# A dedicated semaphore for the closing sum over expert rows, and re-wrapped semaphore declarations

A Trainium2 kernel in raw Bass, reviewed for correctness before it was run.

## The reference

~~~python
import math
import jax, jax.numpy as jnp
from jax import lax
import numpy as np
D_MODEL = 1024
BATCH = 1
SEQ = 512
DEPTH = 1
HEAD_DIM = 64
ATTN_GROUPS = ((128, 1), (512, 4), (2048, 16))
HEADS_PER_GROUP = 4
N_ATTN_HEADS = HEADS_PER_GROUP * len(ATTN_GROUPS)
ATTN_WIDTH = N_ATTN_HEADS * HEAD_DIM
ATTN_OUT_WIDTH = HEADS_PER_GROUP * HEAD_DIM
CONV_WIDTH = D_MODEL
CONV_K = 3
N_BUCKETS = 32
MAX_DISTANCE = 2048
N_EXPERTS = 32
TOP_K = 4
D_EXPERT = D_MODEL
SWIGLU_LIMIT = 7.0
SWIGLU_ALPHA = 1.702
MOE_BLOCK = 128
EPS = 1e-6
IN_SPLITS = (CONV_WIDTH, CONV_WIDTH, CONV_WIDTH, ATTN_WIDTH, ATTN_WIDTH, ATTN_WIDTH, D_MODEL, D_MODEL)
IN_WIDTH = sum(IN_SPLITS)
IN_CUTS = tuple(int(c) for c in np.cumsum(IN_SPLITS)[:-1])
kernel_name = "hybrid_gated_conv_dilated_attn_moe"
def rms_norm(x, g):
    xf = x.astype(jnp.float32)
    y = xf * lax.rsqrt(jnp.mean(xf * xf, axis=-1, keepdims=True) + EPS)
    return (y * g.astype(jnp.float32)).astype(x.dtype)
def t5_causal_bucket(dist):
    max_exact = N_BUCKETS // 2
    d = jnp.maximum(dist.astype(jnp.float32), 1.0)
    large = max_exact + (jnp.log(d / max_exact) / math.log(MAX_DISTANCE / max_exact)
                         * (N_BUCKETS - max_exact)).astype(jnp.int32)
    large = jnp.minimum(large, N_BUCKETS - 1)
    return jnp.where(dist < max_exact, dist, large)
def dilated_window_attention(q, k, v, rel_bias_g, window, dil):
    B, S, H, Dh = q.shape
    blk = window // dil
    L = -(-S // (dil * blk)) * blk
    pad = L * dil - S
    nblk = L // blk
    def to_blocks(t):
        t = jnp.pad(t, ((0, 0), (0, pad), (0, 0), (0, 0))).reshape(B, L, dil, H, Dh)
        return t.transpose(0, 2, 3, 1, 4).reshape(B, dil, H, nblk, blk, Dh)
    def with_prev(t):
        prev = jnp.pad(t, ((0, 0), (0, 0), (0, 0), (1, 0), (0, 0), (0, 0)))[:, :, :, :-1]
        return jnp.concatenate([prev, t], axis=4)
    qb = to_blocks(q)
    kw = with_prev(to_blocks(k))
    vw = with_prev(to_blocks(v))
    qi = jnp.arange(blk)[:, None]
    kj = jnp.arange(2 * blk)[None, :]
    delta = qi + blk - kj
    band = (delta >= 0) & (delta <= blk)
    valid = band[None] & ((jnp.arange(nblk)[:, None, None] > 0) | (kj[None] >= blk))
    bucket = t5_causal_bucket(jnp.clip(delta, 0, blk) * dil)
    bias = rel_bias_g[bucket].transpose(2, 0, 1).astype(jnp.float32)
    logits = jnp.einsum('brhnqd,brhnkd->brhnqk', qb, kw,
                        preferred_element_type=jnp.float32) * (Dh ** -0.5)
    logits = logits + bias[:, None]
    logits = jnp.where(valid, logits, -jnp.inf)
    m = jnp.max(logits, axis=-1, keepdims=True)
    p = jnp.exp(logits - m)
    s = jnp.sum(p, axis=-1, keepdims=True)
    o = jnp.einsum('brhnqk,brhnkd->brhnqd', p, vw.astype(jnp.float32)) / s
    lse = (m + jnp.log(s))[..., 0]
    o = o.reshape(B, dil, H, L, Dh).transpose(0, 3, 1, 2, 4).reshape(B, L * dil, H, Dh)[:, :S]
    lse = lse.reshape(B, dil, H, L).transpose(0, 3, 1, 2).reshape(B, L * dil, H)[:, :S]
    return o, lse
def token_mixer(h, w_in, q_norm_g, k_norm_g, rel_bias, conv_w, w_branch_conv, w_branch_attn, w_out):
    B, S, _ = h.shape
    proj = h @ w_in
    c_b, c_c, c_x, q, k, v, g_conv, g_attn = jnp.split(proj, IN_CUTS, axis=-1)
    u = c_c * c_x
    u = lax.conv_general_dilated(u, conv_w.reshape(CONV_K, 1, CONV_WIDTH).astype(u.dtype),
                                 window_strides=(1,), padding=[(CONV_K - 1, 0)],
                                 dimension_numbers=('NWC', 'WIO', 'NWC'),
                                 feature_group_count=CONV_WIDTH)
    y_conv = (c_b * u) @ w_branch_conv
    q = rms_norm(q.reshape(B, S, N_ATTN_HEADS, HEAD_DIM), q_norm_g)
    k = rms_norm(k.reshape(B, S, N_ATTN_HEADS, HEAD_DIM), k_norm_g)
    v = v.reshape(B, S, N_ATTN_HEADS, HEAD_DIM)
    outs, lses = [], []
    for gi, (window, dil) in enumerate(ATTN_GROUPS):
        hs = slice(gi * HEADS_PER_GROUP, (gi + 1) * HEADS_PER_GROUP)
        o_g, lse_g = dilated_window_attention(q[:, :, hs], k[:, :, hs], v[:, :, hs],
                                              rel_bias[:, hs], window, dil)
        outs.append(o_g)
        lses.append(lse_g)
    outs = jnp.stack(outs, axis=0)
    wts = jax.nn.softmax(jnp.stack(lses, axis=0), axis=0)
    o = jnp.sum(wts[..., None] * outs, axis=0).astype(h.dtype)
    y_attn = o.reshape(B, S, ATTN_OUT_WIDTH) @ w_branch_attn
    merged = jax.nn.sigmoid(g_conv) * y_conv + jax.nn.sigmoid(g_attn) * y_attn
    return merged @ w_out
def moe(h, w_router, b_router, w_gate_up, b_gate_up, w_down, b_down):
    B, S, D = h.shape
    T = B * S
    TK = T * TOP_K
    hf = h.reshape(T, D)
    logits = (hf @ w_router + b_router).astype(jnp.float32)
    top_vals, top_idx = lax.top_k(logits, TOP_K)
    gates = jax.nn.softmax(top_vals, axis=-1).astype(h.dtype)
    flat_e = top_idx.reshape(-1)
    flat_tok = jnp.arange(TK, dtype=jnp.int32) // TOP_K
    order = jnp.argsort(flat_e, stable=True)
    sorted_e = flat_e[order]
    sorted_tok = flat_tok[order]
    sorted_w = gates.reshape(-1)[order]
    counts = jax.ops.segment_sum(jnp.ones((TK,), jnp.int32), flat_e, num_segments=N_EXPERTS)
    start = jnp.cumsum(counts) - counts
    pcounts = (counts + MOE_BLOCK - 1) // MOE_BLOCK * MOE_BLOCK
    pend = jnp.cumsum(pcounts)
    poff = pend - pcounts
    dest = poff[sorted_e] + (jnp.arange(TK, dtype=jnp.int32) - start[sorted_e])
    p_max = TK + N_EXPERTS * MOE_BLOCK
    n_blocks = p_max // MOE_BLOCK
    row_tok = jnp.full((p_max,), T, jnp.int32).at[dest].set(sorted_tok)
    hp = jnp.concatenate([hf, jnp.zeros((1, D), hf.dtype)], axis=0)
    xs = hp[row_tok].reshape(n_blocks, MOE_BLOCK, D)
    block_e = jnp.clip(jnp.searchsorted(pend, jnp.arange(n_blocks) * MOE_BLOCK, side='right'),
                       0, N_EXPERTS - 1)
    def expert_block(args):
        xb, e = args
        gu = xb @ w_gate_up[e] + b_gate_up[e]
        gate, up = gu[:, :D_EXPERT], gu[:, D_EXPERT:]
        gate = jnp.minimum(gate, SWIGLU_LIMIT)
        up = jnp.clip(up, -SWIGLU_LIMIT, SWIGLU_LIMIT)
        act = (up + 1) * (gate * jax.nn.sigmoid(SWIGLU_ALPHA * gate))
        return act @ w_down[e] + b_down[e]
    ys = lax.map(expert_block, (xs, block_e)).reshape(p_max, D)
    y_assign = ys[dest] * sorted_w[:, None]
    out = jax.ops.segment_sum(y_assign, sorted_tok, num_segments=T)
    return out.reshape(B, S, D)
def setup_inputs(seed: int = 0) -> dict:
    key = jax.random.key(seed)
    ks = jax.random.split(key, 20)
    f32 = jnp.float32
    nrm = lambda k, shape, scale: jax.random.normal(k, shape, f32) * scale
    return {
        "x": nrm(ks[0], (BATCH, SEQ, D_MODEL), 1.0),
        "norm1_g": 1.0 + nrm(ks[1], (DEPTH, D_MODEL), 0.01),
        "w_in": nrm(ks[2], (DEPTH, D_MODEL, IN_WIDTH), D_MODEL ** -0.5),
        "q_norm_g": 1.0 + nrm(ks[3], (DEPTH, HEAD_DIM), 0.01),
        "k_norm_g": 1.0 + nrm(ks[4], (DEPTH, HEAD_DIM), 0.01),
        "rel_bias": nrm(ks[5], (N_BUCKETS, N_ATTN_HEADS), 0.1),
        "conv_w": nrm(ks[6], (DEPTH, CONV_K, CONV_WIDTH), CONV_K ** -0.5),
        "w_branch_conv": nrm(ks[7], (DEPTH, CONV_WIDTH, D_MODEL), CONV_WIDTH ** -0.5),
        "w_branch_attn": nrm(ks[8], (DEPTH, ATTN_OUT_WIDTH, D_MODEL), ATTN_OUT_WIDTH ** -0.5),
        "w_out": nrm(ks[9], (DEPTH, D_MODEL, D_MODEL), D_MODEL ** -0.5),
        "norm2_g": 1.0 + nrm(ks[10], (DEPTH, D_MODEL), 0.01),
        "w_router": nrm(ks[11], (DEPTH, D_MODEL, N_EXPERTS), D_MODEL ** -0.5),
        "b_router": nrm(ks[12], (DEPTH, N_EXPERTS), 0.01),
        "w_gate_up": nrm(ks[13], (DEPTH, N_EXPERTS, D_MODEL, 2 * D_EXPERT), D_MODEL ** -0.5),
        "b_gate_up": nrm(ks[14], (DEPTH, N_EXPERTS, 2 * D_EXPERT), 0.01),
        "w_down": nrm(ks[15], (DEPTH, N_EXPERTS, D_EXPERT, D_MODEL), D_EXPERT ** -0.5),
        "b_down": nrm(ks[16], (DEPTH, N_EXPERTS, D_MODEL), 0.01),
    }
def reference(x, norm1_g, w_in, q_norm_g, k_norm_g, rel_bias, conv_w, w_branch_conv,
              w_branch_attn, w_out, norm2_g, w_router, b_router, w_gate_up, b_gate_up,
              w_down, b_down):
    for l in range(DEPTH):
        h = rms_norm(x, norm1_g[l])
        x = x + token_mixer(h, w_in[l], q_norm_g[l], k_norm_g[l], rel_bias, conv_w[l],
                            w_branch_conv[l], w_branch_attn[l], w_out[l])
        h = rms_norm(x, norm2_g[l])
        x = x + moe(h, w_router[l], b_router[l], w_gate_up[l], b_gate_up[l],
                    w_down[l], b_down[l])
    return x
_drawn_inputs = setup_inputs
def setup_inputs(seed=0):
    import zlib
    import numpy as np
    out = dict(_drawn_inputs(seed))
    spreads = {}
    factors = {'q_norm_g': 6.342, 'k_norm_g': 8.0, 'rel_bias': 2.986, 'b_gate_up': 8.0, 'b_down': 8.0}
    for name, (base, spread) in spreads.items():
        noise = np.random.default_rng([zlib.crc32(name.encode()), seed]).standard_normal(out[name].shape)
        drawn = base * np.exp(spread * noise) if base else spread * noise
        out[name] = __import__('jax').numpy.asarray(drawn.astype(out[name].dtype))
    for name, factor in factors.items():
        out[name] = (out[name] * factor).astype(out[name].dtype)
    return out
~~~

## The kernel before

This version passed the check below.

Parts that the change does not touch are left out, as marked.

~~~python
import math
from contextlib import ExitStack
import numpy as np
import concourse.bass as bass
from concourse import mybir
F32 = mybir.dt.float32
F32R = mybir.dt.float32r
BF16 = mybir.dt.bfloat16
U32 = mybir.dt.uint32
ALU = mybir.AluOpType
ACT = mybir.ActivationFunctionType
AX = mybir.AxisListType
P = 128
D = 1024
S = 512
NB = S // P
KD = D // P
DH = 64
HPG = 4
NG = 3
NH = HPG * NG
QT = NH * DH // P
AW = NH * DH
NE = 32
TOPK = 4
LIMIT = 7.0
ALPHA = 1.702
EPS = 1e-6
BUCKETS = 32
WINDOWS = ((128, 1), (512, 4), (2048, 16))
MAXDIST = 2048
NEG = -1e30
NSH = 2 * NB - 1
VEC = 2 * P
MAXOVER = S * TOPK // (P + 1)
MAXBLK = NE + MAXOVER
NCOL = MAXBLK + 1
OUT_OF_RANGE = 1 << 14
RAW = 3
UN = 4
XRAW, XUN = 6, 8
CH = 2048
UH = CH // 2
AHEAD = 3
C_ID, C_TRI, C_BLK, C_ONE, C_IOTA = 0, 128, 256, 384, 512
C_TOK, C_TOK4, C_RMOD = 640, 644, 648
C_END = 649
# ... lines 48 to 87 left out
CHUNKS = weight_chunks()
NF = len(CHUNKS)
UF = 2 * NF
CPE = 12
UPE = 2 * CPE
IN_COL = {"cb": 0, "cc": D, "cx": 2 * D, "q": 3 * D, "k": 3 * D + AW, "v": 3 * D + 2 * AW,
# ... lines 94 to 123 left out
STEPS = front_steps()
# ... lines 125 to 144 left out
EVENTS = tile_events()
EV = {(kind, i): n for n, (kind, i, _, _) in enumerate(EVENTS)}
FREED = []
for _kind, _i, _bank, _eng in EVENTS:
    FREED.append((_eng, 1 + sum(e == _eng for e, _ in FREED)))
DONE = {}
# ... lines 151 to 153 left out
BEFORE = []
for _n, _e in enumerate(EVENTS):
    BEFORE.append(max((m for m in range(_n) if EVENTS[m][2] == _e[2]), default=None))
def hybrid_block(nc, x, norm1_g, w_in, q_norm_g, k_norm_g, rel_bias, conv_w, w_branch_conv,
# ... lines 158 to 160 left out
    with ctx:
        def sb(name, shape, dt=F32):
            return ctx.enter_context(nc.sbuf_tensor(name, shape, dt))
        def sem(name):
            return ctx.enter_context(nc.semaphore(name))
        vec_dram = nc.dram_tensor("toeplitz_vectors", (NH, (NSH + 2) * VEC), F32, kind="Internal").ap()
        h2_dram = nc.dram_tensor("expert_inputs", (S, D), F32, kind="Internal").ap()
        y_dram = nc.dram_tensor("expert_outputs", (S * TOPK, D), F32, kind="Internal").ap()
        ps = ctx.enter_context(nc.psum_tensor("ps", [P, 8, 512], F32))
# ... lines 170 to 184 left out
        with nc.sbuf_tensor("hT", [P, 2, KD, S], F32R) as hT:
# ... lines 186 to 245 left out
        aTh, aTl = aT[:, 0:KD], aT[:, KD:2 * KD]
        bk_A, bk_B, bk_D, bk_T = 0, 2, 4, 6
        x_in = [sem(f"x_in{b}") for b in range(NB)]
        c_in = sem("c_in")
        st_in = sem("st_in")
        bk_in = sem("bk_in")
        vec_out = sem("vec_out")
        tb_in = sem("tb_in")
        rawin = [sem(f"raw_in{r}") for r in range(RAW)]
        xraw_in = [sem(f"xraw_in{r}") for r in range(XRAW)]
        split_hi = sem("split_hi")
        split_lo = sem("split_lo")
        used = sem("used")
        relset = sem("relset")
        pe_small = sem("pe_small")
        small_rd = sem("small_rd")
        pe_vec = sem("pe_vec")
        vec_rd = sem("vec_rd")
        ssq = sem("ssq")
        eps_ok = sem("eps_ok")
        rstd_s = sem("rstd_s")
        xn_ok = sem("xn_ok")
        done = sem("done")
        freed = {"act": sem("freed_act"), "dve": sem("freed_dve")}
        hi_ok = sem("hi_ok")
        squares_ok = sem("squares_ok")
        scores_pe, logits_ok, negmax_ok, exp_ok, recip_ok, probs_ok = [
            sem(n) for n in ("scores_pe", "logits_ok", "negmax_ok", "exp_ok", "recip_ok", "probs_ok")]
        probsT_pe, probsT_a, probsT_d = [sem(n) for n in ("probsT_pe", "probsT_a", "probsT_d")]
        values_pe, oT_hi, oT_lo = [sem(n) for n in ("values_pe", "oT_hi", "oT_lo")]
        conv_ok, z_hi, z_lo = [sem(n) for n in ("conv_ok", "z_hi", "z_lo")]
        merged_ok, merged_hi, merged_lo = [sem(n) for n in ("merged_ok", "merged_hi", "merged_lo")]
        x2_in = sem("x2_in")
        g2_in = sem("g2_in")
        h2_ok = sem("h2_ok")
        h2_out = sem("h2_out")
        h2T_pe, h2T_a, h2T_d = sem("h2T_pe"), sem("h2T_a"), sem("h2T_d")
        logitsT_pe, logitsT_ok = sem("logitsT_pe"), sem("logitsT_ok")
        sum_ok, rstd2_ok = sem("sum_ok"), sem("rstd2_ok")
        wr_in = sem("wr_in")
        logit_rows_pe = sem("logit_rows_pe")
        gp_step = sem("gp_step")
        top4_ok, gate_exp_ok, chosen_ok, ranks_pe = [sem(n) for n in ("top4_ok", "gate_exp_ok", "chosen_ok", "ranks_pe")]
        blocks_ok, offsets_pe, tables_ok, over_ok = [sem(n) for n in ("blocks_ok", "offsets_pe", "tables_ok", "over_ok")]
        down_bias_in, gates_ok, gT_pe, gT_ok, down_bias_pe, x2_biased = [
            sem(n) for n in ("down_bias_in", "gates_ok", "gT_pe", "gT_ok", "down_bias_pe", "x2_biased")]
        bias_in, bias_parts_ok = sem("bias_in"), sem("bias_parts_ok")
        xs_set, ix_set = sem("xs_set"), sem("ix_set")
        chain = sem("chain")
        pchain = sem("pchain")
        column_ok = sem("column_ok")
        hot_ok = sem("hot_ok")
        turned_pe = sem("turned_pe")
        turned_read = sem("turned_read")
        turned_hi = sem("turned_hi")
        xs_in = sem("xs_in")
        gate_clamped, up_clamped, gate_up_ok, sigmoid_ok = [sem(n) for n in ("gate_clamped", "up_clamped", "gate_up_ok", "sigmoid_ok")]
        act_ok = sem("act_ok")
        y_ok = sem("y_ok")
        y_out = sem("y_out")
        rows_copied, rows_moved = sem("rows_copied"), sem("rows_moved")
        rows_free = sem("rows_free")
        final_in = [sem(f"final_in{n}") for n in range(2 * NB)]
        out_stored = sem("out_stored")
        BEGIN, ACT0, ACT1, LOOKUP, ROWS0, ROWS1 = range(6)
        def tile(g, which):
            return 5 * g + (1 + which)
        def hi_tile(g, which):
            return 4 * g + (which if which < LOOKUP else which - 1)
        def unit_base(g):
            return UF if isinstance(g, int) and g == 0 else UPE * g + (UF - 8)
        w_in_v = w_in[0].rearrange("(k p) n -> p k n", p=P)
        w_bc_v = w_branch_conv[0].rearrange("(k p) n -> p k n", p=P)
        w_ba_v = w_branch_attn[0].rearrange("(k p) n -> p k n", p=P)
        w_out_v = w_out[0].rearrange("(k p) n -> p k n", p=P)
        x_v = x[0].rearrange("(i b) d -> i b d", b=NB)
        out_v = out[0].rearrange("(i b) d -> i b d", b=NB)
        h2_v = h2_dram.rearrange("(i b) d -> i b d", b=NB)
        y_v = y_dram.rearrange("(i b k) d -> i b k d", b=NB, k=TOPK)
        def front_source(c):
            name, i = CHUNKS[c]
            cols = slice(256 * i, 256 * i + 256)
            if name == "wba":
                return w_ba_v
            if name == "wbc":
                return w_bc_v[:, :, cols]
            if name == "wo":
                return w_out_v[:, :, cols]
            return w_in_v[:, :, IN_COL[name] + 256 * i:IN_COL[name] + 256 * i + 256]
        def raw_unit(n, slot):
            half = raw[:, slot, UH * (n % 2):UH * (n % 2) + UH]
            if n < UF and CHUNKS[n // 2][0] == "wba":
                return raw[:, slot, :].rearrange("p (k n) -> p k n", k=2)[:, :, 512 * (n % 2):512 * (n % 2) + 512]
            return half
        def expert_raw(g, c):
            q = c if isinstance(g, int) and g == 0 else c - 4
            slot = (q + RAW) % XRAW
            nth = (CPE // XRAW) * g + (q // XRAW + 1)
            return (raw[:, slot, :] if slot < RAW else more_raw[:, slot - RAW, :]), slot, nth
        def expert_unit(i, j):
            slot = j % XUN
            if slot < UN:
                return (w_hi, w_lo)[i][:, slot, :]
            return zT[:, i, 2 * (slot - UN):2 * (slot - UN) + 2, :].rearrange("p k s -> p (k s)")
        def packed(t, n):
            if n < UF and CHUNKS[n // 2][0] == "wba":
# ... lines 352 to 360 left out
        def _(sp):
# ... lines 362 to 386 left out
            for c in range(RAW, NF):
# ... lines 388 to 392 left out
                if CHUNKS[c] == ("wo", 3):
                    sp.wait_ge(merged_ok, KD)
                    for b in range(NB):
                        sp.dma_start(x2[:, b, :], x_v[:, b, :]).then_inc(x2_in, 16)
                    sp.dma_start(g2b, bass.AP(
                        norm2_g.tensor, norm2_g.offset, [[0, P], [1, D]])).then_inc(g2_in, 16)
# ... lines 399 to 411 left out
                    half, k0 = (c - 8) // 2, 2 * (c % 2)
                    src = w_down[0][bass.ds(e, 1)].rearrange("o (h p k) n -> p (o h) k n", h=2, p=P)[
                        :, half, k0:k0 + 2, :]
                    dst = dst.rearrange("p (k n) -> p k n", k=2)
                sp.dma_start(dst, src).then_inc(xraw_in[slot], 16)
            sp.wait_ge(used, 2 * CHUNKS.index(("wo", 0)))
            for c in range(RAW):
                load_expert(0, c, 0, first=True)
            sp.wait_ge(split_lo, UF)
            for c in range(RAW, XRAW):
                load_expert(0, c, 0, first=True)
            sp.wait_ge(h2_ok, NB)
            for b in range(NB):
                sp.dma_start(h2_v[:, b, :], h2[:, b, :]).then_inc(h2_out, 16)
            for c in range(XRAW, 8):
                load_expert(0, c, 0)
            sp.wait_ge(h2T_pe, KD)
            sp.wait_ge(h2_out, 16 * NB)
            sp.dma_start(bdn, b_down[0]).then_inc(down_bias_in, 16)
            with sp.Fori(1, NE) as g:
                for c in range(CPE):
                    load_expert(g, c, g if c < 8 else g - 1)
            sp.wait_ge(over_ok, 1)
            sp.wait_ge(blocks_ok, 2)
            nblk = sp.value_load(ublk[0:1, NCOL:NCOL + 1], min_val=NE, max_val=MAXBLK)
            with sp.If(nblk > NE):
                with sp.Fori(NE, nblk) as g:
                    e = sp.value_load(ublk[0:1, bass.ds(g, 1)], min_val=0, max_val=NE - 1)
                    before = sp.value_load(ublk[0:1, bass.ds(g - 1, 1)], min_val=0, max_val=NE - 1)
                    for c in range(CPE):
                        load_expert(g, c, e if c < 8 else before)
            last_e = sp.value_load(ublk[0:1, bass.ds(nblk - 1, 1)], min_val=0, max_val=NE - 1)
            for c in range(4):
                load_expert(nblk, c, last_e, what=8 + c)
            sp.wait_ge(y_out, 16 * nblk)
            places = [raw[:, 0:2, :].rearrange("p a n -> p (a n)"),
                      more_raw[:, 0:2, :].rearrange("p a n -> p (a n)"), work[:, :], r3[:, 0:4 * D]]
            for b in range(NB):
                for k in range(0, TOPK, 2):
                    sp.dma_start(places[b][:, D * k:D * k + 2 * D].rearrange("p (k d) -> p k d", k=2),
                                 y_v[:, b, k:k + 2]).then_inc(final_in[2 * b + k // 2], 16)
            for b in range(NB):
                sp.wait_ge(rows_moved, nblk + (TOPK * b + TOPK + 1))
                sp.dma_start(out_v[:, b, :], x2[:, b, :]).then_inc(out_stored, 16)
            sp.wait_ge(out_stored, 16 * NB)
        @block.tensor
        def _(pe):
            def bank_free(ev):
                before = BEFORE[ev]
                if before is not None:
                    eng, n = FREED[before]
                    pe.wait_ge(freed[eng], n)
            def three(dst, a_hi, a_lo, b_hi, b_lo, start, stop):
                pe.matmul(dst, a_hi, b_hi, start=start, stop=False)
                pe.matmul(dst, a_hi, b_lo, start=False, stop=False)
                return pe.matmul(dst, a_lo, b_hi, start=False, stop=stop)
            pe.wait_ge(bk_in, 32)
            pe.wait_ge(relset, 1)
            nv = (NSH + 2) * VEC
            for j in range(5):
                w = min(512, nv - 512 * j)
                pe.matmul(ps[0:NH, j, 0:w], relm, bk_sb[:, 512 * j:512 * j + w],
                          start=True, stop=True).then_inc(pe_vec, 1)
            pe.wait_ge(c_in, 16)
            pe.wait_ge(st_in, 16 * 7)
            pe.transpose(ps[:, 7, 0:34 + KD], stage, ident[0:34 + KD, 0:34 + KD]).then_inc(pe_small, 1)
            pe.wait_ge(vec_rd, 5)
            pe.wait_ge(small_rd, 1)
            for b in range(NB):
                pe.wait_ge(xn_ok, b + 1)
            for k in range(KD):
                for b in range(NB):
                    last = pe.transpose(ps[:, k, P * b:P * b + P], xin[:, b, P * k:P * k + P], ident)
                last.then_inc(done, 1)
            def unit(n, tiles=(0, 1)):
                name, i = CHUNKS[n // 2]
                if 0 in tiles:
                    pe.wait_ge(split_lo, n + 1)
                wh, wl = w_hi[:, n % UN, :], w_lo[:, n % UN, :]
                h = n % 2
                if name == "wba":
                    wh = wh.rearrange("p (k n) -> p k n", k=2)
                    wl = wl.rearrange("p (k n) -> p k n", k=2)
                    pe.wait_ge(oT_lo, HPG * NB)
                    for m in range(4):
# ... lines 497 to 604 left out
            last.then_inc(logit_rows_pe, 1)
            pe.wait_ge(chosen_ok, 1)
            pe.matmul(ps[:, 1, 0:P], cst[:, C_TRI:C_TRI + P], msk.rearrange("p b e -> p (b e)"),
                      start=True, stop=False)
            for c in range(NB - 1):
                later = NB - 1 - c
                last = pe.matmul(ps[:, 1, NE * (c + 1):P].rearrange("p (b e) -> p b e", b=later), ones,
                                 msk[:, c:c + 1, :].to_broadcast([P, later, NE]), start=False, stop=(c == NB - 2))
            last.then_inc(ranks_pe, 1)
            for b in range(NB):
                last = pe.matmul(ps[0:NE, 2, 0:1], msk[:, b, :], ones[:, 0:1], start=(b == 0), stop=(b == NB - 1))
            last.then_inc(ranks_pe, 1)
            def lookup(g):
                for b in range(NB):
# ... lines 619 to 622 left out
            lookup(0)
            pe.wait_ge(blocks_ok, 1)
            nb_all = nbk[:, 3:4].to_broadcast([NE, P])
            pe.matmul(ps[:, 3, 0:NE], nb_all, cst[0:NE, C_TRI:C_TRI + NE], start=True, stop=True)
            pe.matmul(ps[:, 3, NE:2 * NE], nb_all, cst[0:NE, C_TRI:C_TRI + NE], start=True, stop=False)
            pe.matmul(ps[:, 3, NE:2 * NE], nb_all, ident[0:NE, 0:NE], start=False, stop=True).then_inc(offsets_pe, 1)
            def turn_rows(half):
                for k in range(4):
# ... lines 631 to 640 left out
            pe.wait_ge(bias_parts_ok, 1)
            pe.wait_ge(blocks_ok, 2)
            nblk = pe.value_load(ublk[0:1, NCOL:NCOL + 1], min_val=NE, max_val=MAXBLK)
            def gate_up(g, j):
# ... lines 645 to 726 left out
        def _(sc):
# ... lines 728 to 858 left out
            nc.scalar.activation(lgT, ps[0:NE, 0, :], ACT.Copy).then_inc(logitsT_ok, 1)
            sc.wait_ge(top4_ok, 1)
            nc.scalar.activation(gate, gate, ACT.Exp).then_inc(gate_exp_ok, 1)
            for j in range(6, XUN):
                split_expert(0, j)
            for half in range(2):
                sc.wait_ge(turned_pe, 2 + half)
                nc.scalar.activation(xTh[:, 4 * half:4 * half + 4, :],
                                     ps[:, bk_T + half, :].rearrange("p (k n) -> p k n", n=P),
                                     ACT.Copy).then_inc(turned_hi, 1)
            sc.wait_ge(blocks_ok, 2)
            sc.wait_ge(tables_ok, 1)
            nblk = sc.value_load(ublk[0:1, NCOL:NCOL + 1], min_val=NE, max_val=MAXBLK)
            def turned(g, which, dst, bank):
# ... lines 873 to 875 left out
            def sigmoid(g, half):
                sc.wait_ge(gate_clamped, 2 * g + half + 1)
                nc.scalar.activation(sgb, g1b, ACT.Sigmoid, scale=ALPHA).then_inc(sigmoid_ok, 1)
            def store_y(g, units, stored):
                sc.wait_ge(used, units)
# ... lines 881 to 915 left out
        def _(ve):
# ... lines 917 to 929 left out
            link(nc.vector.tensor_copy(small[:, :], ps[:, 7, 0:34 + KD]))
            nc.vector.tensor_scalar(small[:, 32:33], small[:, 32:33], DH ** -0.5, None, ALU.mult).then_inc(small_rd, 1)
            ve.wait_ge(rstd_s, 1)
            link(nc.vector.reciprocal(stat[:, 4:8], stat[:, 4:8]))
            for b in range(NB):
                nc.vector.tensor_scalar(xin[:, b, :], xin[:, b, :], stat[:, 4 + b:5 + b], None,
                                        ALU.mult).then_inc(xn_ok, 1)
            for n in range(AHEAD):
                split(n)
# ... lines 939 to 944 left out
            def convolve(m, t):
# ... lines 946 to 954 left out
                nc.vector.scalar_tensor_tensor(y2[:, 0:2, 1:P], u2[:, 2:4, 0:P - 1], tap[0], y2[:, 0:2, 1:P],
                                               ALU.mult, ALU.add).then_inc(conv_ok, 1)
            for kind, n in STEPS:
                if kind == "unit":
# ... lines 959 to 979 left out
                    for m in range(2):
                        t = 2 * i + m
                        if name == "cx":
# ... lines 983 to 985 left out
                            nc.vector.tensor_tensor(cu[:, m, :], cu[:, m, :], ps[:, EVENTS[ev][2], :],
                                                    ALU.mult).then_inc(freed["dve"], 1)
                        if name == "cx" and m == 1:
                            ve.wait_ge(freed["dve"], FREED[ev][1])
# ... lines 990 to 992 left out
                        if name == "cb":
# ... lines 994 to 996 left out
                            nc.vector.tensor_tensor(yv[:, m, :], yv[:, m, :], ps[:, EVENTS[ev][2], :],
                                                    ALU.mult).then_inc(freed["dve"], 1)
                            ve.wait_ge(z_hi, t + 1)
                            nc.vector.tensor_tensor(zT[:, 1, t, :], yv[:, m, :], zT[:, 0, t, :].bitcast(F32),
                                                    ALU.subtract).then_inc(z_lo, 1)
                        if name == "wbc":
# ... lines 1003 to 1007 left out
                            nc.vector.tensor_tensor(t1[:, t, :], cu[:, m, :], ps[:, EVENTS[ev][2], :],
                                                    ALU.mult).then_inc(freed["dve"], 1)
                        if name == "ga":
                            ve.wait_ge(freed["act"], FREED[EV[("ga", t)]][1])
# ... lines 1012 to 1016 left out
                elif kind == "ss":
# ... lines 1018 to 1026 left out
                    if j < QT:
                        dst = dst[:, :, ::-1]
                    nc.vector.scalar_tensor_tensor(dst, a, g, b, ALU.mult, ALU.mult).then_inc(freed["dve"], 1)
                elif kind == "M":
                    hh, b = divmod(n, NB)
# ... lines 1032 to 1041 left out
                    ve.wait_ge(logits_ok, n + 1)
                    nc.vector.tensor_scalar(stat[:, 8:9], stat[:, 10:11], -1.0, None, ALU.mult).then_inc(negmax_ok, 1)
                    ve.wait_ge(exp_ok, n + 1)
                    nc.vector.reciprocal(stat[:, 11:12], stat[:, 9:10]).then_inc(recip_ok, 1)
# ... lines 1046 to 1063 left out
            def half_turned(k):
                ve.wait_ge(h2T_pe, k + 1)
                nc.vector.tensor_scalar(h2T[:, k, :], ps[:, k, :], small[:, 34 + k:35 + k], None,
                                        ALU.mult).then_inc(h2T_d, 1)
            half_turned(1)
            ve.wait_ge(rstd_s, 2)
# ... lines 1070 to 1074 left out
            for b in range(NB):
                nc.vector.scalar_tensor_tensor(h2[:, b, :], x2[:, b, :], stat[:, 16 + b:17 + b], g2b,
                                               ALU.mult, ALU.mult).then_inc(h2_ok, 1)
            for j in range(2):
                split_expert(0, j)
# ... lines 1080 to 1092 left out
            nc.vector.tensor_tensor(gate, top8[:, :, 0:TOPK], top8[:, :, 0:1].to_broadcast([P, NB, TOPK]),
                                    ALU.subtract).then_inc(top4_ok, 1)
            ve.wait_ge(top4_ok, 1)
            nc.vector.tensor_reduce(msk, ohk.rearrange("p b k e -> p b e k"), AX.X, ALU.add).then_inc(chosen_ok, 1)
            link(nc.vector.scalar_tensor_tensor(k4, ohk[:, :, 2, :], 2.0, ohk[:, :, 1, :], ALU.mult, ALU.add))
            link(nc.vector.scalar_tensor_tensor(k4, ohk[:, :, 3, :], 3.0, k4, ALU.mult, ALU.add))
# ... lines 1099 to 1103 left out
            link(last)
            ve.wait_ge(ranks_pe, 1)
            ve.wait_ge(chosen_ok, 1)
            link(nc.vector.scalar_tensor_tensor(sg1, ps[:, 1, 0:P].rearrange("p (b e) -> p b e", b=NB), 1.0, msk,
                                                ALU.add, ALU.mult))
            for b in range(NB):
                nc.vector.tensor_scalar(hot[:, b, :], cst[:, C_IOTA:C_IOTA + P], sg1[:, b, 0:1], None,
                                        ALU.is_equal).then_inc(hot_ok, 1)
            nc.vector.tensor_copy(sg[:, :, 0:NE], sg1).then_inc(tables_ok, 1)
            ve.wait_ge(ranks_pe, 2)
            link(nc.vector.tensor_scalar(nbk[:, 0:1], ps[0:NE, 2, 0:1], P + 0.5, None, ALU.is_gt))
            link(nc.vector.tensor_scalar(nbk[:, 1:2], ps[0:NE, 2, 0:1], 2 * P + 0.5, None, ALU.is_gt))
            link(nc.vector.tensor_scalar(nbk[:, 2:3], ps[0:NE, 2, 0:1], 3 * P + 0.5, None, ALU.is_gt))
            link(nc.vector.tensor_tensor(nbk[:, 0:1], nbk[:, 0:1], nbk[:, 1:2], ALU.add))
            nc.vector.tensor_tensor(nbk[:, 3:4], nbk[:, 0:1], nbk[:, 2:3], ALU.add).then_inc(blocks_ok, 1)
            ve.wait_ge(turned_pe, 1)
            ve.wait_ge(ix_set, 1)
            nc.vector.tensor_scalar(uix[:, 0:2], ps[:, bk_T, 0:2], float(OUT_OF_RANGE), None,
                                    ALU.add).then_inc(turned_read, 1)
            ve.wait_ge(turned_read, 1)
            nc.vector.tensor_copy(uix[:, 2:3], uix[:, 1:2]).then_inc(rows_moved, 1)
            for j in range(2, 4):
                split_expert(0, j)
            ve.wait_ge(offsets_pe, 1)
            nc.vector.tensor_copy(off32, ps[:, 3, 0:NE])
            link(nc.vector.tensor_copy(inc32, ps[:, 3, NE:2 * NE]))
            nc.vector.tensor_scalar(ublk[:, NCOL + 1:NCOL + 2], ps[:, 3, 2 * NE - 1:2 * NE], float(NE - 1), None,
                                    ALU.add)
            nc.vector.tensor_scalar(ublk[:, NCOL:NCOL + 1], ps[:, 3, 2 * NE - 1:2 * NE], float(NE), None,
                                    ALU.add).then_inc(blocks_ok, 1)
            for j in range(4, 6):
                split_expert(0, j)
            for half in range(2):
                ve.wait_ge(turned_hi, half + 1)
                dst = xTl[:, 4 * half:4 * half + 4, :]
                nc.vector.tensor_tensor(dst, ps[:, bk_T + half, :].rearrange("p (k n) -> p k n", n=P),
                                        xTh[:, 4 * half:4 * half + 4, :].bitcast(F32),
                                        ALU.subtract).then_inc(turned_read, 1)
            ve.wait_ge(blocks_ok, 2)
            nblk = ve.value_load(ublk[0:1, NCOL:NCOL + 1], min_val=NE, max_val=MAXBLK)
            def activate(g, half):
                bank = bk_A + 2 * half
                ve.wait_ge(used, unit_base(g) + (8 * half + 8))
                nc.vector.tensor_scalar(g1b, ps[:, bank, :], LIMIT, None, ALU.min).then_inc(gate_clamped, 1)
                nc.vector.tensor_scalar(u1b, ps[:, bank + 1, :], LIMIT, -LIMIT, ALU.min,
                                        ALU.max).then_inc(up_clamped, 1)
                ve.wait_ge(up_clamped, 2 * g + (half + 1))
                nc.vector.scalar_tensor_tensor(u1b, u1b, 1.0, g1b, ALU.add, ALU.mult).then_inc(gate_up_ok, 1)
                ve.wait_ge(gate_up_ok, 2 * g + (half + 1))
                ve.wait_ge(sigmoid_ok, 2 * g + (half + 1))
                ve.wait_ge(turned_pe, tile(g, ACT0 + half))
                nc.vector.tensor_tensor(act[:, half, :], u1b, sgb, ALU.mult).then_inc(act_ok, 1)
            def turned(g, which, hi, lo, bank):
                ve.wait_ge(turned_hi, hi_tile(g, which))
                nc.vector.tensor_tensor(lo, ps[:, bank, :].rearrange("p (k n) -> p k n", n=P), hi.bitcast(F32),
                                        ALU.subtract).then_inc(turned_read, 1)
            def row_numbers(g):
                ve.wait_ge(turned_pe, tile(g, LOOKUP))
                ve.wait_ge(rows_moved, g + 1)
                nc.vector.tensor_scalar(uix[:, 0:2], ps[:, bk_T, 0:2], float(OUT_OF_RANGE), None,
                                        ALU.add).then_inc(turned_read, 1)
            def shift_rows(g):
# ... lines 1166 to 1168 left out
                ve.wait_ge(rows_copied, g + 1)
                nc.vector.tensor_copy(uix[:, 2:5], ushift[:, :]).then_inc(rows_moved, 1)
            ve.sem_inc(act_ok, 1)
            def gates():
                ve.wait_ge(gate_exp_ok, 1)
                link(nc.vector.tensor_reduce(stat[:, 20:24], gate, AX.X, ALU.add))
                link(nc.vector.reciprocal(stat[:, 20:24], stat[:, 20:24]))
                link(nc.vector.tensor_tensor(gate, gate, stat[:, 20:24].unsqueeze(2).to_broadcast([P, NB, TOPK]),
                                             ALU.mult))
                for b in range(NB):
                    last = nc.vector.tensor_tensor(ohk[:, b], ohk[:, b],
                                                   gate[:, b, :].unsqueeze(2).to_broadcast([P, TOPK, NE]), ALU.mult)
                link(last)
                nc.vector.tensor_reduce(gmat, ohk.rearrange("p b k e -> p b e k"), AX.X, ALU.add).then_inc(gates_ok, 1)
# ... lines 1183 to 1191 left out
                    shift_rows(0)
            turned(0, ROWS0, xTh[:, 0:4, :], xTl[:, 0:4, :], bk_T)
            turned(0, ROWS1, xTh[:, 4:8, :], xTl[:, 4:8, :], bk_T + 1)
            activate(0, 1)
            with ve.Fori(1, nblk) as g:
                for j in range(UPE):
                    split_expert(g, j)
                    if j == 5:
                        turned(g, ACT0, aTh[:, 0:4, :], aTl[:, 0:4, :], bk_T)
                    if j == 7:
                        turned(g, ACT1, aTh[:, 4:8, :], aTl[:, 4:8, :], bk_T + 1)
                    if j == 9:
                        row_numbers(g)
                    if j == 12:
                        activate(g, 0)
                    if j == 16:
                        shift_rows(g)
                    if j == 20:
                        activate(g, 1)
                    if j == 21:
                        turned(g, ROWS0, xTh[:, 0:4, :], xTl[:, 0:4, :], bk_T)
                turned(g, ROWS1, xTh[:, 4:8, :], xTl[:, 4:8, :], bk_T + 1)
            for pos in range(8):
                split_expert(nblk, pos)
                if pos == 1:
                    turned(nblk, ACT0, aTh[:, 0:4, :], aTl[:, 0:4, :], bk_T)
                    turned(nblk, ACT1, aTh[:, 4:8, :], aTl[:, 4:8, :], bk_T + 1)
            ve.wait_ge(gT_pe, 1)
            nc.vector.tensor_copy(gT, ps[0:NE, 0, :]).then_inc(gT_ok, 1)
            for b in range(NB):
                ve.wait_ge(down_bias_pe, b + 1)
                nc.vector.tensor_tensor(x2[:, b, :], x2[:, b, :],
                                        ps[:, 2 * (b % 2):2 * (b % 2) + 2, :].rearrange("p a n -> p (a n)"),
                                        ALU.add).then_inc(x2_biased, 1)
            ve.wait_ge(x2_biased, NB)
            places = [raw[:, 0:2, :].rearrange("p a n -> p (a n)"),
                      more_raw[:, 0:2, :].rearrange("p a n -> p (a n)"), work[:, :], r3[:, 0:4 * D]]
            for b in range(NB):
                for k in range(TOPK):
                    if k % 2 == 0:
                        ve.wait_ge(final_in[2 * b + k // 2], 16)
                    nc.vector.scalar_tensor_tensor(x2[:, b, :], places[b][:, D * k:D * k + D], gate[:, b, k:k + 1],
                                                   x2[:, b, :], ALU.mult, ALU.add).then_inc(rows_moved, 1)
                    if k + 1 < TOPK:
                        ve.wait_ge(rows_moved, nblk + (TOPK * b + k + 2))
        @block.gpsimd
        def _(gp):
            links = [0]
            def link(ins):
                links[0] += 1
                ins.then_inc(pchain, 1)
                gp.wait_ge(pchain, links[0])
            gp.sem_inc(rows_free, 2)
            gp.wait_ge(bias_in, 16 * 3)
            gp.wait_ge(c_in, 16)
            link(nc.gpsimd.tensor_copy(bpart, braw))
            link(nc.gpsimd.tensor_tensor(braw, braw, bpart, ALU.subtract))
            link(nc.gpsimd.tensor_copy(btmp, braw))
            link(nc.gpsimd.tensor_copy(bpart[NE:2 * NE, :], btmp[NE:2 * NE, :]))
            link(nc.gpsimd.tensor_tensor(braw, braw, btmp, ALU.subtract))
            nc.gpsimd.tensor_copy(bpart[2 * NE:3 * NE, :], braw[2 * NE:3 * NE, :]).then_inc(bias_parts_ok, 1)
            gp.wait_ge(bias_parts_ok, 1)
            link(nc.gpsimd.tensor_scalar(
                sel[:, 0:NE, :], cst[0:3 * NE, C_IOTA:C_IOTA + NE].unsqueeze(2).to_broadcast([3 * NE, NE, P]),
                cst[0:3 * NE, C_RMOD:C_RMOD + 1], None, ALU.is_equal))
            gp.wait_ge(h2_out, 16 * NB)
            gp.wait_ge(h2T_pe, KD)
            nc.gpsimd.memset(xs, 0.0).then_inc(xs_set, 1)
            last_token, last_row = gp.to_reg(S - 1), gp.to_reg(S * TOPK - 1)
            def slots(g):
                nc.gpsimd.tensor_copy(stat[:, 24:28], sg[:, :, bass.ds(g, 1)].rearrange("p b o -> p (b o)")
                                      ).then_inc(column_ok, 1)
                gp.wait_ge(column_ok, g)
                gp.sem_inc(gp_step, 1)
                for b in range(NB):
                    nc.gpsimd.tensor_scalar(hot[:, b, :], cst[:, C_IOTA:C_IOTA + P], stat[:, 24 + b:25 + b], None,
                                            ALU.is_equal).then_inc(hot_ok, 1)
            def gather():
                nc.gpsimd.indirect_dma_start(
                    out=xs, out_offset=None, in_=h2_dram,
                    in_offset=bass.IndirectOffsetOnAxis(ap=uix[:, 0:1], axis=0),
                    bounds_check=last_token, oob_is_err=False).then_inc(xs_in, 16)
            gp.wait_ge(tables_ok, 1)
            gp.wait_ge(xs_set, 1)
            gp.wait_ge(turned_read, 1)
            gather()
            jrow = cst[:, C_IOTA:C_IOTA + MAXOVER].unsqueeze(2).to_broadcast([P, MAXOVER, NE])
# ... lines 1279 to 1288 left out
            def over_experts():
# ... lines 1290 to 1292 left out
                link(nc.gpsimd.tensor_scalar(ov2, ov2, 0.5, None, ALU.is_lt))
                link(nc.gpsimd.tensor_tensor(ov1, ov1, ov2, ALU.mult))
                link(nc.gpsimd.tensor_tensor(ov2, ov1, erow, ALU.mult))
                link(nc.gpsimd.tensor_copy(eb[:, 0:NE], cst[:, C_IOTA:C_IOTA + NE]))
                link(nc.gpsimd.memset(eb[:, MAXBLK:NCOL], 1.0))
# ... lines 1298 to 1300 left out
            def over_slots(b):
                link(nc.gpsimd.tensor_tensor(ov2, off_b, jrow, ALU.subtract))
                link(nc.gpsimd.tensor_scalar(ov2, ov2, float(P), None, ALU.mult))
                link(nc.gpsimd.tensor_tensor(ov2, ov2, sg1[:, b, :].unsqueeze(1).to_broadcast([P, MAXOVER, NE]),
                                             ALU.add))
                link(nc.gpsimd.tensor_tensor(ov2, ov2, ov1, ALU.mult))
                total(sg[:, b, over], ov2)
                link(nc.gpsimd.tensor_tensor(ov2, ov1, k4[:, b, :].unsqueeze(1).to_broadcast([P, MAXOVER, NE]),
                                             ALU.mult))
                total(lk[:, b, over, 1], ov2)
                link(nc.gpsimd.tensor_scalar(lk[:, b, over, 1], lk[:, b, over, 1],
                                             cst[:, C_TOK4 + b:C_TOK4 + b + 1], None, ALU.add))
            def over_selectors():
                link(nc.gpsimd.tensor_scalar(sel[:, over, :], eb[0:3 * NE, over].unsqueeze(2).to_broadcast(
                    [3 * NE, MAXOVER, P]), cst[0:3 * NE, C_RMOD:C_RMOD + 1], None, ALU.is_equal))
                link(nc.gpsimd.tensor_scalar(eb, eb, 1.0, -1.0, ALU.max, ALU.add))
                nc.gpsimd.tensor_copy(ublk[:, 0:NCOL], eb).then_inc(over_ok, 1)
                gp.wait_ge(over_ok, 1)
            gp.wait_ge(blocks_ok, 2)
            nblk = gp.value_load(ublk[0:1, NCOL:NCOL + 1], min_val=NE, max_val=MAXBLK)
            but_one = gp.value_load(ublk[0:1, NCOL + 1:NCOL + 2], min_val=NE - 1, max_val=MAXBLK - 1)
# ... lines 1322 to 1328 left out
            def scatter(g, col, outputs):
                gp.wait_ge(y_ok, outputs)
                gp.wait_ge(rows_moved, g + 1)
                gp.sem_inc(gp_step, 1)
                nc.gpsimd.indirect_dma_start(
# ... lines 1334 to 1360 left out
INS = ["x", "norm1_g", "w_in", "q_norm_g", "k_norm_g", "rel_bias", "conv_w", "w_branch_conv", "w_branch_attn",
       "w_out", "norm2_g", "w_router", "b_router", "w_gate_up", "b_gate_up", "w_down", "b_down"]
def kernel(**inputs):
# ... lines 1364 to 1370 left out
    for name, a in given.items():
        arrays[f"in_{name}"] = a
        args.append(nc.dram_tensor(f"in_{name}", a.shape, mybir.dt.from_np(a.dtype), kind="ExternalInput").ap())
    args.append(nc.dram_tensor("out", (1, S, D), F32, kind="ExternalOutput").ap())
# ... lines 1375 to 1378 left out
~~~

## The change

The closing sum adds four gated expert rows into each quarter of `x2`. It used to count its steps on `rows_moved`, the semaphore that also counts moves of the row-number table in the expert loop. The change gives the sum its own semaphore, `summed`, so its waits are constants and no longer need the run-time block count. Three long declaration lines are also wrapped, with no change in names or order.

~~~diff
--- before.py
+++ after.py
@@ -284,10 +284,12 @@
         sum_ok, rstd2_ok = sem("sum_ok"), sem("rstd2_ok")
         wr_in = sem("wr_in")
         logit_rows_pe = sem("logit_rows_pe")
         gp_step = sem("gp_step")
-        top4_ok, gate_exp_ok, chosen_ok, ranks_pe = [sem(n) for n in ("top4_ok", "gate_exp_ok", "chosen_ok", "ranks_pe")]
-        blocks_ok, offsets_pe, tables_ok, over_ok = [sem(n) for n in ("blocks_ok", "offsets_pe", "tables_ok", "over_ok")]
+        top4_ok, gate_exp_ok, chosen_ok, ranks_pe = [
+            sem(n) for n in ("top4_ok", "gate_exp_ok", "chosen_ok", "ranks_pe")]
+        blocks_ok, offsets_pe, tables_ok, over_ok = [
+            sem(n) for n in ("blocks_ok", "offsets_pe", "tables_ok", "over_ok")]
         down_bias_in, gates_ok, gT_pe, gT_ok, down_bias_pe, x2_biased = [
             sem(n) for n in ("down_bias_in", "gates_ok", "gT_pe", "gT_ok", "down_bias_pe", "x2_biased")]
         bias_in, bias_parts_ok = sem("bias_in"), sem("bias_parts_ok")
         xs_set, ix_set = sem("xs_set"), sem("ix_set")
@@ -298,15 +300,17 @@
         turned_pe = sem("turned_pe")
         turned_read = sem("turned_read")
         turned_hi = sem("turned_hi")
         xs_in = sem("xs_in")
-        gate_clamped, up_clamped, gate_up_ok, sigmoid_ok = [sem(n) for n in ("gate_clamped", "up_clamped", "gate_up_ok", "sigmoid_ok")]
+        gate_clamped, up_clamped, gate_up_ok, sigmoid_ok = [
+            sem(n) for n in ("gate_clamped", "up_clamped", "gate_up_ok", "sigmoid_ok")]
         act_ok = sem("act_ok")
         y_ok = sem("y_ok")
         y_out = sem("y_out")
         rows_copied, rows_moved = sem("rows_copied"), sem("rows_moved")
         rows_free = sem("rows_free")
         final_in = [sem(f"final_in{n}") for n in range(2 * NB)]
+        summed = sem("summed")
         out_stored = sem("out_stored")
         BEGIN, ACT0, ACT1, LOOKUP, ROWS0, ROWS1 = range(6)
         def tile(g, which):
             return 5 * g + (1 + which)
@@ -450,9 +454,9 @@
                 for k in range(0, TOPK, 2):
                     sp.dma_start(places[b][:, D * k:D * k + 2 * D].rearrange("p (k d) -> p k d", k=2),
                                  y_v[:, b, k:k + 2]).then_inc(final_in[2 * b + k // 2], 16)
             for b in range(NB):
-                sp.wait_ge(rows_moved, nblk + (TOPK * b + TOPK + 1))
+                sp.wait_ge(summed, TOPK * (b + 1))
                 sp.dma_start(out_v[:, b, :], x2[:, b, :]).then_inc(out_stored, 16)
             sp.wait_ge(out_stored, 16 * NB)
         @block.tensor
         def _(pe):
@@ -1230,11 +1234,11 @@
                 for k in range(TOPK):
                     if k % 2 == 0:
                         ve.wait_ge(final_in[2 * b + k // 2], 16)
                     nc.vector.scalar_tensor_tensor(x2[:, b, :], places[b][:, D * k:D * k + D], gate[:, b, k:k + 1],
-                                                   x2[:, b, :], ALU.mult, ALU.add).then_inc(rows_moved, 1)
+                                                   x2[:, b, :], ALU.mult, ALU.add).then_inc(summed, 1)
                     if k + 1 < TOPK:
-                        ve.wait_ge(rows_moved, nblk + (TOPK * b + k + 2))
+                        ve.wait_ge(summed, TOPK * b + k + 1)
         @block.gpsimd
         def _(gp):
             links = [0]
             def link(ins):
~~~

## The check

The check is the build for the chip, then a run in the instruction-level simulator with its race detector on. The run must end, and the outputs must be finite and agree with the reference within bounds. The ways it can end:

A. it passes
B. a data race: two accesses to the same memory (SBUF, PSUM or DRAM) that nothing orders, a PSUM bank conflict among them
C. a semaphore race: a wait that different increments can meet, or an increment or clear that is not ordered with a wait and can change what the wait sees
D. deadlock or hang: instructions wait on each other for ever, whether the build finds the cycle, the simulator stops, or the run times out
E. NaN or inf turns up in an output or on the way
F. wrong values: finite, but they differ from the reference by more than the check allows
G. a read of memory that was never written or still holds another tile's data, or an access out of bounds
H. the build refuses the kernel: no space, an operand or instruction that the hardware rules do not allow, or a check of the builder such as low-precision accumulation
I. the chip stops the program with an error

## The review, before the run

**Counts on the new semaphore.** `summed` is raised only by the `scalar_tensor_tensor` of the closing loop. That gives one increment per (b, k), so 4 per b and 16 in all. After step k the vector engine waits for `TOPK * b + k + 1`, which is exactly the number of sums issued so far. For b=0 the waits are 1, 2, 3. For b=1 they are 5, 6, 7, and for b=3 they are 13, 14, 15. Each wait sits behind the increments it needs on the same engine, so none can block.

The store waits `sp.wait_ge(summed, TOPK * (b + 1))`, that is 4, 8, 12, 16. These are met only after the fourth term of that b, and all of them are reachable.

**Equivalence with the old waits.** `rows_moved` rises once at the first copy into `uix[:, 2:3]`, once in `shift_rows(0)`, and once per trip of `Fori(1, nblk)`. It therefore stands at nblk + 1 when the closing sum begins. The old vector wait `nblk + (TOPK * b + k + 2)` is (nblk + 1) + (4b + k + 1). The old store wait is (nblk + 1) + 4(b + 1). Subtracting the offset gives the new constants, both for nblk = 32 and for the largest value, 32 + 15 = 47.

**Remaining users of `rows_moved`.** `row_numbers(g)` and `scatter(g, ...)` wait for g + 1. With g at most nblk, the largest need is nblk + 1, which the loop reaches without the sums. A wait in the unseen lines above nblk + 1 would now hang. If such a wait fed a scatter, the old version would already have been circular: the sums need `final_in`, which needs `y_out` at 16 * nblk, which needs every scatter. Only a wait that feeds no scatter could have been lost, and nothing shown suggests one.

**Ordering of `x2`.** The bias additions end in `ve.wait_ge(x2_biased, NB)` before the first sum. Within one b, each read of `x2[:, b, :]` follows the wait on the previous write. There is no wait after k = 3, but the next b uses a different slice of `x2`, as before. The output DMA reads a slice only after its fourth sum, and no later instruction writes that slice.

**Ordering of `places`.** The DMAs into `raw`, `more_raw`, `work` and `r3` still follow `sp.wait_ge(y_out, 16 * nblk)`. Each pair of rows is read after its own `final_in` reaches 16. Neither side is touched.

**Ordering lost with the old wait.** The old vector wait also covered the last `shift_rows` write to `uix`. The closing sum reads only `places`, `gate` and `x2`. The store queue reads only `x2`. No buffer depended on the extra edge. The last scatter still orders itself against `uix` through its own `rows_moved` wait.

**Semaphore race.** `summed` has one incrementing engine, one increment site and no clear. The sums execute in order on that engine. `rows_moved` also keeps a single incrementing engine in the code shown.

**Resources and registers.** The declarations come to about 113 semaphores with the new one. The Trainium skill's overview gives 256 per NeuronCore, so there is room. `nblk` is still used on both engines: in the `y_out` wait on sync, and in the loop bound and `split_expert(nblk, pos)` on vector. No register is left without a use.

**Re-wrapped declarations.** The tuples keep the same names and order, so each variable is bound to the same semaphore name.

**Numerics and layout.** The operands, scalars and order of the sums are unchanged, and no shape or dtype moves.

**Least trusted place.** It is the set of `rows_moved` waits in the lines left out, especially the end of the gpsimd block. The formulas shown all stop at nblk + 1. A hidden local called `summed` would also clash, with nothing to suggest one.

Chances: A 96%, B 1%, C 1%, D 1%, E 0.2%, F 0.3%, G 0.2%, H 0.2%, I 0.1%.

Forecast: A

## The result

The version passed the check.

## Which parts matter

Each of these was run through the same check:

- the change without its part at lines 288 to 289 (from `top4_ok, gate_exp_ok, chosen_ok, ranks_pe = [sem(n) for n in ("top4_ok`) of the kernel before: passed the check
- the change without its part at lines 302 to 302 (from `gate_clamped, up_clamped, gate_up_ok, sigmoid_ok = [sem(n) for n in ("`) of the kernel before: passed the check
- the change without its part at lines 1234 to 1236 (from `x2[:, b, :], ALU.mult, ALU.add).then_inc(rows_moved, 1)`) of the kernel before: deadlocked ("DeadlockException: Deadlock detected! / simulate(): machine quiescent with 5 timeline(s) still parked — deadlock: /   core 0 I-502: parked on SemWait { wait: SyncWait { sync_type: semaphore, id: 211, ant_name: Some("summed"), wait_mode: sem_ge_imm, wait_value: Some(4), wait_reg: None }, receive_overhead_ns: 0 }")

## Why

**The counts on `summed`.** The only increment is `x2[:, b, :], ALU.mult, ALU.add).then_inc(summed, 1)`, so the count after step (b, k) is 4b + k + 1. The wait that follows, `ve.wait_ge(summed, TOPK * b + k + 1)`, asks for that number: 1, 2, 3 for b = 0 and 13, 14, 15 for b = 3. The stores wait for `TOPK * (b + 1)`, that is 4, 8, 12, 16, and the last sum brings the count to 16.

**Why the vector waits are needed.** Within a slice, each sum after the first reads the `x2[:, b, :]` that the sum before it wrote. The Trainium skill's VectorE page says that the drain between two such instructions does not make a read after a write safe and that a semaphore does. A wait one lower, `TOPK * b + k`, would be met before the previous sum had finished. A wait one higher would stop the engine on a sum that it had not yet issued. Neither slip was run.

**Why the stores are safe.** `sp.wait_ge(summed, TOPK * (b + 1))` stands before the DMA out of `x2[:, b, :]`. The four sums of slice b are done at that count, and later sums write other slices. Only one engine raises `summed` and nothing clears it.

**Why the old counts agree.** `rows_moved` rises once at the copy into `uix[:, 2:3]`, once in `shift_rows(0)`, and once in each of the nblk - 1 trips of `Fori(1, nblk)`. It stands at nblk + 1 before the closing sum. Taking that from `nblk + (TOPK * b + k + 2)` leaves 4b + k + 1, and taking it from the old store wait leaves 4(b + 1). The run-time block count cancels.

**What the change takes from `rows_moved`.** It now ends at nblk + 1, not nblk + 17. The waits shown, in `row_numbers` and `scatter`, ask for g + 1. Any wait in the unprinted lines that needed more would have hung; the passing run shows that none did on these inputs.

**The run that decides.** With lines 1234 to 1236 left as they were, the sums raise `rows_moved` while the stores still wait on `summed`. In code order, the sync block issues the `final_in` loads, then waits, then stores. The vector block, later in the source, holds the sums. The vector engine is not held up by the stores, since the loads it needs were issued before the wait.

No instruction raises `summed` in that variant, so the sync engine waits for ever. The tool message names this wait: `ant_name: Some("summed")`, `wait_value: Some(4)`, which is the store for b = 0. The message counts five parked timelines, and the waits of the other four are not printed.

So the increment and the store's wait have to move together. The opposite half, new increments with the old store wait, was not run. By the count it would wait for nblk + 5 where `rows_moved` stops at nblk + 1.

**The wrapped declarations.** Undoing either wrapped part passed, which fits tuples whose names and order are unchanged.

**What is not settled.** The runs do not say which nblk the inputs gave, or whether the `nblk > NE` branch was taken. The new constants do not depend on it. No run tests the gaps between neighbouring counts. Whether the change affects speed is not shown.

## On a chip

No chip run is shown, so timing and behaviour on the device stay open. By the code, the new ordering rests on increments attached to the sums themselves, and the Trainium skill's PSUM page says that such increments fire on completion; nothing shown points to a difference on the chip.

## The review in hindsight

The forecast was right. The deciding step was the subtraction: "Subtracting the offset gives the new constants". It was backed by counting `rows_moved` to nblk + 1 and by listing the waits shown on both semaphores.

The run without the vector part supports the same account, since the sync engine parked on the very first store wait, for 4. The review also named the real exposure, a hidden wait on `rows_moved` above nblk + 1, and the passing run closed it for these inputs.

One small weakness concerns the semaphore budget. The review counted about 113 declared semaphores against 256 and concluded that there was room. The tool message gives `summed` the id 211. In declaration order `summed` is the 112th, so ids that run in that order would begin near 100. The room is then nearer 40 than 140. The conclusion stands, but the count of names in the code may not be the whole use of the id space.

## What to carry to other kernels

When a counter is split in two, move every increment and every wait of the moved use together; here one side left behind deadlocked at the first wait. Work out the old counter's value at the point of the split, subtract it from each old wait, and compare the result with the new constants. Then list the waits that stay on the old counter and check that its lower final value still reaches the highest of them. Check too what else each moved wait ordered, since on the old counter it also covered the earlier increments.
